# A change to a kernel

A Trainium2 kernel in Tile. Each change is traced through the code before it is run; then its result is given, and at the end why.

## The inputs

From the reference program:

~~~python
D_MODEL = 1024
BATCH = 1
SEQ = 1024
DEPTH = 1
N_MEM = 256
EPS = 1e-6
SSD_D_INNER = D_MODEL
SSD_HEAD_DIM = 64
SSD_HEADS = SSD_D_INNER // SSD_HEAD_DIM
SSD_GROUPS = 4
SSD_HEADS_PER_GROUP = SSD_HEADS // SSD_GROUPS
SSD_STATE = 128
SSD_CONV = 4
SSD_CHUNK = 128
SSD_CONV_DIM = SSD_D_INNER + 2 * SSD_GROUPS * SSD_STATE
DIL_PAIRS = ((128, 1), (512, 4), (2048, 16))
DIL_HEADS_PER_GROUP = 4
DIL_HEAD_DIM = 64
DIL_HEADS = len(DIL_PAIRS) * DIL_HEADS_PER_GROUP
DIL_WIDTH = DIL_HEADS * DIL_HEAD_DIM
DIL_OUT_WIDTH = DIL_HEADS_PER_GROUP * DIL_HEAD_DIM
MEM_HEADS = 4
MEM_HEAD_DIM = 192
MEM_WIDTH = MEM_HEADS * MEM_HEAD_DIM
ROPE_THETA = 500000.0
ROPE_FRACTION = 4
PEER_HEADS = 8
PEER_N_KEYS = 128
PEER_EXPERTS = PEER_N_KEYS * PEER_N_KEYS
PEER_QUERY_DIM = 256
PEER_TOPK = 16
PEER_BLOCK = 64
N_BRANCHES = 3
OFF_Z = 0
OFF_XBC = OFF_Z + SSD_D_INNER
OFF_DT = OFF_XBC + SSD_CONV_DIM
OFF_DQ = OFF_DT + SSD_HEADS
OFF_DK = OFF_DQ + DIL_WIDTH
F32 = jnp.float32
~~~

The reference program's inputs, by name, type and shape:

~~~text
x: float32 [1, 1024, 1024]
mem: float32 [1, 256, 1024]
positions: int32 [1, 1024]
norm_mix_w: float32 [1, 1024]
w_in: float32 [1, 1024, 9232]
ssd_conv_w: float32 [1, 4, 2048]
ssd_conv_b: float32 [1, 2048]
ssd_dt_bias: float32 [1, 16]
ssd_a_log: float32 [1, 16]
ssd_d: float32 [1, 16]
ssd_norm_w: float32 [1, 1024]
dil_q_norm_w: float32 [1, 64]
dil_k_norm_w: float32 [1, 64]
mem_norm_w: float32 [1, 1024]
w_mem_kv: float32 [1, 1024, 1536]
mem_q_norm_w: float32 [1, 192]
mem_k_norm_w: float32 [1, 192]
w_ssd_br: float32 [1, 1024, 1024]
w_dil_br: float32 [1, 256, 1024]
w_mem_br: float32 [1, 768, 1024]
w_out: float32 [1, 1024, 1024]
norm_ffn_w: float32 [1, 1024]
peer_w_query: float32 [1, 1024, 2048]
peer_sub_keys: float32 [1, 8, 2, 128, 128]
peer_down: float32 [1, 16384, 1024]
peer_up: float32 [1, 16384, 1024]
~~~

## The kernel

This version passes the check below. Parts that the changes do not touch are left out, as marked.

~~~python
import math
from contextlib import ExitStack
import numpy as np
import concourse.bass as bass
import concourse.tile as tile
from concourse import mybir
from concourse._compat import with_exitstack
F32 = mybir.dt.float32
F32R = mybir.dt.float32r
I32 = mybir.dt.int32
U32 = mybir.dt.uint32
AF = mybir.ActivationFunctionType
ALU = mybir.AluOpType
AX = mybir.AxisListType
P = 128
D = 1024
S = 1024
HB = 512
NT = 4
NMEM = 256
EPS = 1e-6
OFF_Z = 0
OFF_XBC = 1024
OFF_DT = 3072
OFF_DQ = 3088
OFF_DK = OFF_DQ + 768
OFF_DV = OFF_DK + 768
OFF_MQ = OFF_DV + 768
OFF_GATE = OFF_MQ + 768
TOPK = 16
PAIRS = [(a, min(TOPK, TOPK // (a + 1))) for a in range(TOPK)]
NCAND = sum(n for _, n in PAIRS)
NEG = -1e30
SLAB = 528
C_ID, C_LE, C_GT, C_MCUR, C_MPREV, C_M3C, C_M3P, C_Q2 = 0, 128, 256, 384, 512, 640, 768, 896
C_SEL, C_INV = 1408, 1432
N_CST = 1440
K_ID, K_IOTA, N_KEEP = 0, 128, 256
V_MIX, V_FFN, V_MEM, V_SSD, V_CW, V_CB, V_D = 0, 8, 16, 24, 32, 96, 112
N_VEC = 120
R_DTB, R_ALOG, R_DQ, R_DK, R_MQ, R_MK = 0, 16, 32, 96, 160, 352
N_ROW = 544
# ... lines 43 to 50 left out
    c[:, C_MPREV:C_MPREV + P] = np.where(col >= row, 0.0, NEG)
    same = (row % 4) == (col % 4)
    c[:, C_M3C:C_M3C + P] = np.where(same & (col // 4 <= row // 4), 0.0, NEG)
    c[:, C_M3P:C_M3P + P] = np.where(same, 0.0, NEG)
    for r in range(4):
        for p in range(P):
            c[p, C_Q2 + r * P + 4 * (p % 32) + r] = 1.0
    for k in range(6):
        for p in range(P):
            c[p, C_SEL + k * 4 + (k * P + p) // 192] = 1.0
    c[:, C_INV:C_INV + 8] = np.exp(np.float32(-math.log(500000.0) * (2.0 / 16)) * np.arange(8, dtype=np.float32))
    keep = np.zeros((P, N_KEEP), np.float32)
    keep[:, K_ID:K_ID + P] = row == col
    keep[:, K_IOTA:K_IOTA + P] = col
    return c, keep
NA = 2
GATHERED = [t for t in range(8) if t % 4 < (4 - NA if t < 4 else NA)]
DENSE = [t for t in range(8) if t not in GATHERED]
ND = len(DENSE)
HEADS_A = [0, 1], [2, 3]
HEADS_B = [6, 7], [4, 5]
LAG = 6
AHEAD = 32
KEPT = 14
NSL = 21
URGENT = 300
EVAC = 300
G1, G2, G3, H1, H3, L1, L2, L3, WG = 2.2, 2.2, 2.2, 3.0, 2.0, 4.5, 4.5, 2.0, 6.0
POOLDOT = 300
ND_ROWS, NU_ROWS, PIN = 3, 3, 1
LOW = 0
NWR = 4
NWH = 3
NWORK = 14
GROUP = 4
WT = 16
@with_exitstack
def tile_hybrid_block(ctx: ExitStack, tc: tile.TileContext, keep_d, cst_d, vec_d, row_d, pos_d, xT_d, memT_d, w_in, w_mem_kv,
                      w_ssd_br, w_dil_br, w_mem_br, w_out, w_query, subk_d, down_d, up_d, downT_d, out, taps=None):
    nc = tc.nc
    count = [0]
    pe_us = [0.0]
    def pool(name, stack=ctx, space=None, side="left"):
        kw = {"space": space} if space else {}
        if space != bass.MemoryType.DRAM:
            kw.update(side=side, reuse_waits="tile")
        return stack.enter_context(tc.tile_pool(name=name, bufs=1, **kw))
    fixed = pool("fixed")
    gsmall = pool("gsmall")
    upool = pool("upool")
    wpool = pool("wpool")
    small = pool("small")
    rows4 = pool("rows4")
    dram = pool("dram", space=bass.MemoryType.DRAM)
    front_stack = ctx.enter_context(ExitStack())
    early_stack = front_stack.enter_context(ExitStack())
    ffix = pool("ffix", front_stack, side="right")
    fsmall = pool("fsmall", front_stack, side="right")
    slabs = pool("slabs", front_stack, side="right")
    psum = pool("psum", early_stack, space=bass.MemoryType.PSUM)
    psums = {"mm": (psum, 4), "s": (psum, 4)}
    def new(pl, shape, dt, tag, bufs):
        count[0] += 1
        return pl.tile(shape, dt, tag=tag, name=f"{tag}_{count[0]}", bufs=bufs)
    def slab(dt=F32, width=512):
        return new(slabs, [P, SLAB], dt, "slab", NSL)[:, :width]
    def work(dt=F32, width=512):
        return new(slabs, [P, SLAB], dt, "work", NWORK)[:, :width]
    def uslab(dt=F32, width=512):
        return new(upool, [P, 512], dt, "uslab", 16)[:, :width]
    def tiny(n, dt=F32, tag="tiny", bufs=12):
        return new(small, [P, 64], dt, tag, bufs)[:, :n]
    def tiny2(n, dt=F32, tag="tiny2", bufs=6):
        return new(fsmall if tag in ("tiny2", "dt") else small, [P, 128 if tag == "tiny2" else n], dt, tag, bufs)[:, :n]
    def gtiny(n, dt, tag, bufs):
        return new(gsmall, [P, n], dt, tag, bufs)[:, :n]
    def bank(tag):
        pl, bufs = psums[tag]
        return new(pl, [P, 512], F32, tag, bufs)
    def big_ps():
        return bank("mm")
    def ps():
        return bank("s")
    def cost(ap, rate):
        n = 1
        for x in ap.shape[1:]:
            n *= x
        pe_us[0] += rate * max(n, 64) / 2400.0
    def mm(o, lhsT, rhs, **kw):
        cost(o, 4 if rhs.dtype == F32 else 1)
        nc.tensor.matmul(o, lhsT, rhs, **kw)
    def tr(o, x, i):
        cost(o, 2)
        nc.tensor.transpose(o, x, i)
    def tap(name, index, ap):
        if taps and name in taps:
            nc.sync.dma_start(taps[name][index], ap)
    keep = fixed.tile([P, N_KEEP], F32, name="keep")
    nc.sync.dma_start(keep, keep_d)
    vec = fixed.tile([P, N_VEC], F32, name="vec")
# ... lines 151 to 153 left out
    cst = ffix.tile([P, N_CST], F32, name="cst")
    nc.sync.dma_start(cst, cst_d)
    row = ffix.tile([P, N_ROW], F32, name="row")
    nc.sync.dma_start(row, row_d.partition_broadcast(P))
    pos_i = ffix.tile([P, 8], I32, name="pos_i")
# ... lines 159 to 161 left out
    ones = ffix.tile([P, P], F32, name="ones")
    nc.gpsimd.memset(ones, 1.0)
    last_w = [None]
    def after_weights():
        return tc.issue_after(last_w[0].ins) if last_w[0] is not None else ExitStack()
    def par(*jobs):
        alive = {i: 0.0 for i in range(len(jobs))}
        got = [None] * len(jobs)
        while alive:
            i = min(alive, key=alive.get)
# ... lines 172 to 179 left out
    def some(gen, n):
        for _ in range(n):
            if next(gen, "end") == "end":
                return
            yield
    def chain(*gens):
        got = []
        for g in gens:
            got.append((yield from g))
        return got
    def rsqrt(src, n, mul, add):
        x = tiny(n)
        nc.vector.tensor_scalar(out=x, in0=src, scalar1=mul, scalar2=add, op0=ALU.mult, op1=ALU.add)
        i = tiny(n, I32)
        nc.vector.tensor_scalar(out=i, in0=x.bitcast(I32), scalar1=1, scalar2=None, op0=ALU.logical_shift_right)
        y = tiny(n)
        nc.vector.tensor_scalar(out=y.bitcast(I32), in0=i, scalar1=-1.0, scalar2=float(0x5F3759DF), op0=ALU.mult, op1=ALU.add)
        t = tiny(n)
        for _ in range(3):
            nc.vector.scalar_tensor_tensor(t, y, -0.5, y, op0=ALU.mult, op1=ALU.mult)
            nc.vector.tensor_tensor(out=t, in0=t, in1=x, op=ALU.mult)
            nc.vector.scalar_tensor_tensor(y, t, 1.5, y, op0=ALU.add, op1=ALU.mult)
        return y
    def split(src, hi, lo):
        nc.scalar.copy(hi, src)
        nc.vector.tensor_tensor(out=lo, in0=src, in1=hi.bitcast(F32), op=ALU.subtract)
    def rms_bcast(chunks, ntile, inv_n, eps):
        w = ntile * P
        wide = ps()
        for k, c in enumerate(chunks):
            s = work(width=w)
            nc.scalar.activation(out=s, in_=c, func=AF.Square)
            mm(wide[0:1, 0:w], ones[:, 0:1], s, start=k == 0, stop=k == len(chunks) - 1)
        s = work(width=w)[0:1, :]
        nc.scalar.copy(s, wide[0:1, 0:w])
        ss = ps()
        for i in range(ntile):
            tr(ss[:, i:i + 1], s[:, i * P:(i + 1) * P], ident[0:1, 0:1])
        r = rsqrt(ss[:, 0:ntile], ntile, inv_n, eps)
        b = ps()
        for i in range(ntile):
            mm(b[:, i * P:(i + 1) * P], r[:, i:i + 1].to_broadcast([P, P]), ident, start=True, stop=True)
        return b[:, 0:w]
    def weight_block(w, cols, k0, nk):
        width = sum(n for _, n in cols)
        def block(dt, tag, bufs):
            return new(wpool, [P, 512], dt, tag, bufs)[:, 0:nk * width].rearrange("p (k c) -> p k c", k=nk)
        raw = block(F32, "wraw", NWR)
        at = 0
        for c0, n in cols:
            last_w[0] = nc.sync.dma_start(raw[:, :, at:at + n],
                                          w[k0 * P:(k0 + nk) * P, c0:c0 + n].rearrange("(k p) c -> p k c", p=P))
            at += n
        hi, lo = block(F32R, "whi", NWH), block(F32R, "wlo", NWH)
        with tc.high_priority(offset=URGENT):
            split(raw, hi, lo)
        return hi, lo
    def mm_feat(w, cols, nk, act, evac, before_last=None):
        starts = [c0 + at for c0, n in cols for at in range(0, n, P)]
        wide = 4 if psums["mm"][1] == 4 else 2
        for c0 in range(0, len(starts), wide):
            group = starts[c0:c0 + wide]
            now = []
            for x in group:
                if now and now[-1][0] + now[-1][1] == x:
                    now[-1] = (now[-1][0], now[-1][1] + P)
                else:
                    now.append((x, P))
            step = 4 // len(group)
            acc = [big_ps() for _ in group]
            for k0 in range(0, nk, step):
                hi, lo = weight_block(w, now, k0, step)
                for c in range(len(group)):
                    for k in range(step):
                        ah, al = act[k0 + k]
                        first, last = k0 + k == 0, k0 + k == nk - 1
                        h, l = hi[:, k, c * P:(c + 1) * P], lo[:, k, c * P:(c + 1) * P]
                        mm(acc[c], h, ah, start=first, stop=False)
                        mm(acc[c], h, al, start=False, stop=False)
                        mm(acc[c], l, ah, start=False, stop=last)
                yield
                if before_last and k0 + 2 * step == nk:
                    before_last()
            for c in range(len(group)):
                with tc.high_priority(offset=EVAC):
                    evac(c0 + c, acc[c])
    def mm_tok(w, cols, nk, act, pick, ntile, evac):
# ... lines 267 to 269 left out
        for k0 in range(0, nk, step):
            hi, lo = weight_block(w, cols, k0, step)
            for i in range(ntile):
                for k in range(step):
                    ah, al = pick(act[k0 + k][0], i), pick(act[k0 + k][1], i)
                    first, last = k0 + k == 0, k0 + k == nk - 1
                    o = acc[i // per][:, i % per, :]
                    mm(o, ah, hi[:, k, :], start=first and i % per == 0, stop=False, skip_group_check=True)
                    mm(o, ah, lo[:, k, :], start=False, stop=False, skip_group_check=True)
                    mm(o, al, hi[:, k, :], start=False, stop=last, skip_group_check=True)
            yield
        for n in range(ntile // per):
            with tc.high_priority(offset=EVAC):
                evac(n, acc[n])
    def natural(ap, i):
        return ap[:, i * P:(i + 1) * P]
    def by4(ap, i):
        return ap[:, i:HB:4]
    picks = [natural, by4, by4]
    cos16 = ffix.tile([P, 8, 16], F32, name="cos16")
    sin16 = ffix.tile([P, 8, 16], F32, name="sin16")
# ... lines 291 to 293 left out
    a3 = ang.rearrange("p (t f) -> p t f", f=8)
    nc.vector.tensor_copy(a3, cst[:, C_INV:C_INV + 8].unsqueeze(1).to_broadcast([P, 8, 8]))
    nc.vector.tensor_tensor(out=a3, in0=a3, in1=pos_f.unsqueeze(2).to_broadcast([P, 8, 8]), op=ALU.mult)
    turns = tiny(64)
    nc.vector.tensor_scalar(out=turns, in0=ang, scalar1=1.0 / (2 * math.pi), scalar2=12582912.0, op0=ALU.mult, op1=ALU.add)
    nc.vector.tensor_scalar(out=turns, in0=turns, scalar1=12582912.0, scalar2=None, op0=ALU.subtract)
    c1 = 6.28125
    c2 = 0.00193500518798828125
# ... lines 302 to 307 left out
    PI = 3.1415925
    for src, dst, at in ((quarter, cos16, 0), (ang, sin16, 8)):
        nc.vector.tensor_scalar(out=src, in0=src, scalar1=PI, scalar2=-PI, op0=ALU.min, op1=ALU.max)
        nc.scalar.activation(out=dst[:, :, at:at + 8], in_=src.rearrange("p (t f) -> p t f", f=8), func=AF.Sin)
    nc.vector.tensor_copy(cos16[:, :, 8:16], cos16[:, :, 0:8])
    nc.vector.tensor_scalar(out=sin16[:, :, 0:8], in0=sin16[:, :, 8:16], scalar1=-1.0, scalar2=None, op0=ALU.mult)
    cw = ffix.tile([P, 80], F32, name="cw")
    nc.vector.tensor_scalar(out=cw, in0=vec[:, V_CW:V_CW + 80], scalar1=0.5, scalar2=None, op0=ALU.mult)
    a_neg = ffix.tile([P, 16], F32, name="a_neg")
    nc.scalar.activation(out=a_neg, in_=row[:, R_ALOG:R_ALOG + 16], func=AF.Exp)
    nc.vector.tensor_scalar(out=a_neg, in0=a_neg, scalar1=-1.0, scalar2=None, op0=ALU.mult)
    mqk = ffix.tile([P, 192], F32, name="mqk")
    nc.vector.tensor_tensor(out=mqk, in0=row[:, R_MQ:R_MQ + 192], in1=row[:, R_MK:R_MK + 192], op=ALU.mult)
    halo = ffix.tile([P, 16, 3], F32, name="halo")
    state = ffix.tile([P, 4, 256], F32, name="state")
    nc.gpsimd.memset(halo, 0.0)
    nc.gpsimd.memset(state, 0.0)
    def norm_u(src_d, t0, width, vcol):
        xs = []
        for k in range(8):
            x = slab(width=width)
            with after_weights():
                nc.sync.dma_start(x, src_d[k * P:(k + 1) * P, t0:t0 + width])
            xs.append(x)
        b = rms_bcast(xs, width // P, 1.0 / D, EPS)
        for k in range(8):
            nc.vector.scalar_tensor_tensor(xs[k], xs[k], vec[:, vcol + k:vcol + k + 1], b, op0=ALU.mult, op1=ALU.mult)
        return xs
    def split_u(xs):
        u = []
        for x in xs:
            hi, lo = uslab(F32R), uslab(F32R)
            split(x, hi, lo)
            u.append((hi, lo))
        return u
    y_park = dram.tile([2, 16, P, HB], F32, name="y_park")
    Y_AT = [0, 8, 10]
    Y_N = [8, 2, 6]
    W_BR = [w_ssd_br, w_dil_br, w_mem_br]
    def park_y(hf, b, k, y):
        nc.sync.dma_start(y_park[hf, Y_AT[b] + k], y)
    def gated(hf, u, q, b, merged):
        gate = [None] * 4
        def take_gate(c, p):
            gate[c] = slab()
            nc.scalar.activation(out=gate[c], in_=p, func=AF.Tanh, scale=0.5)
        def take_branch(c, p):
            if merged[4 * q + c] is None:
                merged[4 * q + c] = gate[c]
                nc.vector.scalar_tensor_tensor(gate[c], gate[c], 1.0, p, op0=ALU.add, op1=ALU.mult)
            else:
                nc.vector.scalar_tensor_tensor(gate[c], gate[c], 1.0, p, op0=ALU.add, op1=ALU.mult)
                m = merged[4 * q + c]
                nc.gpsimd.tensor_tensor(out=m, in0=m, in1=gate[c], op=ALU.add)
# ... lines 362 to 365 left out
        def __init__(self, n, chunk, loads=True):
            self.n, self.chunk, self.loads = n, chunk, loads
            self.raw, self.done = {}, {}
        def fetch(self, k):
            if k < self.n and k not in self.raw:
                self.raw[k] = slab()
                with after_weights():
                    nc.sync.dma_start(self.raw[k], self.chunk(k))
        def prepare(self, k=0):
            if k < self.n and k not in self.done:
                if self.loads:
                    self.fetch(k)
                hi, lo = slab(F32R), slab(F32R)
                split(self.raw[k] if self.loads else self.chunk(k), hi, lo)
                self.done[k] = hi, lo
                if self.loads:
                    self.fetch(k + 1)
                    self.fetch(k + 2)
        def __getitem__(self, k):
            self.prepare(k)
            self.prepare(k + 1)
            return self.done[k]
    def ssd_dt(hf, u):
        raw = new(wpool, [P, 128], F32, "wdt", 1)
# ... lines 390 to 462 left out
        def take_z(c, pst):
            sz[c] = slab()
            nc.scalar.activation(out=sz[c], in_=pst, func=AF.Tanh, scale=0.5)
            nc.vector.scalar_tensor_tensor(sz[c], sz[c], 1.0, pst, op0=ALU.add, op1=ALU.mult)
        yield from mm_feat(w_in, [(OFF_Z + 256 * g, 256)], 8, u, take_z)
        return xbc, sz
    def ssd_scan(hf, g, dts, proj):
# ... lines 470 to 472 left out
        for c in range(NT):
# ... lines 474 to 481 left out
            nc.vector.tensor_tensor(out=xd[:, 0:256].rearrange("p (h d) -> p h d", h=4), in0=tp[:, 0:256].rearrange("p (h d) -> p h d", h=4),
                                    in1=dt[:, hs].unsqueeze(2).to_broadcast([P, 4, 64]), op=ALU.mult)
            nc.vector.tensor_tensor(out=xd[:, 256:512].rearrange("p (h d) -> p h d", h=4), in0=xd[:, 0:256].rearrange("p (h d) -> p h d", h=4),
                                    in1=dec[:, hs].unsqueeze(2).to_broadcast([P, 4, 64]), op=ALU.mult)
            btok = new(fsmall, [P, 256], F32, "btok", 2)
            nc.scalar.copy(btok[:, 0:128], tp[:, 256:384])
            G = work()
            G3 = G.rearrange("p (h s) -> p h s", h=4)
            nc.gpsimd.tensor_tensor(out=G3, in0=le.unsqueeze(1).to_broadcast([P, 4, P]),
                                    in1=da[:, hs].unsqueeze(2).to_broadcast([P, 4, P]), op=ALU.mult)
            sg = ps()
            mm(sg, gt, G, start=True, stop=True)
            L = work()
            nc.scalar.activation(out=L, in_=sg, func=AF.Exp)
            nc.vector.tensor_tensor(out=btok[:, 128:256], in0=tp[:, 384:512], in1=le, op=ALU.mult)
            L3 = L.rearrange("p (h s) -> p h s", h=4)
            nc.vector.tensor_tensor(out=L3, in0=L3, in1=btok[:, 128:256].unsqueeze(1).to_broadcast([P, 4, P]), op=ALU.mult)
            yp = ps()
            mm(yp[:, 256:512], cT[:, cols], state[:, g, :], start=True, stop=True, skip_group_check=True)
            for h in range(4):
                mm(yp[:, h * 64:(h + 1) * 64], L3[:, h, :], xd[:, h * 64:(h + 1) * 64], start=True, stop=True, skip_group_check=True)
            yt = G[:, 0:256]
            nc.vector.tensor_tensor(out=yt.rearrange("p (h d) -> p h d", h=4), in0=yp[:, 256:512].rearrange("p (h d) -> p h d", h=4),
                                    in1=dec[:, 128 + c * 16 + 4 * g:128 + c * 16 + 4 * g + 4].unsqueeze(2).to_broadcast([P, 4, 64]), op=ALU.mult)
            nc.vector.tensor_tensor(out=yt, in0=yt, in1=yp[:, 0:256], op=ALU.add)
            sp = ps()
# ... lines 508 to 511 left out
            tot = dec[:, 64 + c * 16 + 4 * g:64 + c * 16 + 4 * g + 4]
            nc.gpsimd.tensor_tensor(out=st3, in0=st3, in1=tot.unsqueeze(2).to_broadcast([P, 4, 64]), op=ALU.mult)
            nc.vector.tensor_tensor(out=state[:, g, :], in0=state[:, g, :], in1=sp[:, 0:256], op=ALU.add)
            for q in range(2):
# ... lines 516 to 521 left out
        for q in range(2):
            nc.vector.scalar_tensor_tensor(y[q], y[q], vec[:, V_SSD + 2 * g + q:V_SSD + 2 * g + q + 1], b, op0=ALU.mult, op1=ALU.mult)
            tap("yssd", (slice((2 * g + q) * P, (2 * g + q + 1) * P), slice(hf * HB, hf * HB + HB)), y[q])
            park_y(hf, 0, 2 * g + q, y[q])
    kv = {}
    kv_park = dram.tile([3, P, 4, 512], F32, name="kv_park")
    def dil_project(hf, u, g):
        qk = [None] * NT
        ss = tiny(32)
        def take_qk(i, pst):
            qk[i] = slab()
            nc.scalar.copy(qk[i], pst[:, 0, :])
            sq = slab()
            nc.scalar.activation(out=sq, in_=pst[:, 0, :], func=AF.Square)
            nc.vector.tensor_reduce(out=ss[:, i * 8:(i + 1) * 8], in_=sq.rearrange("p (h d) -> p h d", d=64), axis=AX.X, op=ALU.add)
        yield from mm_tok(w_in, [(OFF_DQ + 256 * g, 256), (OFF_DK + 256 * g, 256)], 8, u, natural, NT, take_qk)
        r = rsqrt(ss, 32, 1.0 / 64, EPS)
        for i in range(NT):
            q3 = qk[i].rearrange("p (h d) -> p h d", d=64)
            nc.vector.tensor_tensor(out=q3, in0=q3, in1=r[:, i * 8:(i + 1) * 8].unsqueeze(2).to_broadcast([P, 8, 64]), op=ALU.mult)
            for j, rr in ((0, R_DQ), (1, R_DK)):
                nc.gpsimd.tensor_tensor(out=q3[:, 4 * j:4 * j + 4, :], in0=q3[:, 4 * j:4 * j + 4, :],
                                        in1=row[:, rr:rr + 64].unsqueeze(1).to_broadcast([P, 4, 64]), op=ALU.mult)
            a = tiny2(128).rearrange("p (h d) -> p h d", d=16)
            b = tiny2(128).rearrange("p (h d) -> p h d", d=16)
            tt = hf * NT + i
            nc.gpsimd.tensor_tensor(out=b[:, :, 0:8], in0=q3[:, :, 8:16], in1=sin16[:, tt, 0:8].unsqueeze(1).to_broadcast([P, 8, 8]), op=ALU.mult)
            nc.gpsimd.tensor_tensor(out=b[:, :, 8:16], in0=q3[:, :, 0:8], in1=sin16[:, tt, 8:16].unsqueeze(1).to_broadcast([P, 8, 8]), op=ALU.mult)
            nc.vector.tensor_tensor(out=a, in0=q3[:, :, 0:16], in1=cos16[:, tt, :].unsqueeze(1).to_broadcast([P, 8, 16]), op=ALU.mult)
            nc.vector.tensor_tensor(out=q3[:, :, 0:16], in0=a, in1=b, op=ALU.add)
        vs = [slab(), slab()]
        def take_v(n, pst):
            nc.scalar.copy(vs[n], pst)
        yield from mm_tok(w_in, [(OFF_DV + 256 * g, 256)], 8, u, picks[g], NT, take_v)
        qkT = []
        for ch in range(4):
            tp = ps()
            for i in range(NT):
                tr(tp[:, i * P:(i + 1) * P], qk[i][:, ch * P:(ch + 1) * P], ident)
            dst = slab()
            nc.scalar.copy(dst, tp)
            qkT.append(dst)
            yield
        for i in range(NT):
            kv[hf, g, i] = ([picks[g](k, i) for k in qkT[2:4]], vs[i // 2][:, (i % 2) * 256:(i % 2) * 256 + 256])
        if hf == 0:
            if g:
                for n, t in enumerate(qkT[2:4] + vs):
                    nc.sync.dma_start(kv_park[g, :, n, :], t)
            else:
                for n in range(2):
                    nc.sync.dma_start(kv_park[0, :, 0, n * P:(n + 1) * P], kv[0, 0, NT - 1][0][n])
                nc.sync.dma_start(kv_park[0, :, 0, 256:512], kv[0, 0, NT - 1][1])
        return qkT[0:2]
    def kv_load(g):
        ts = []
        for n in range(4 if g else 1):
            t = slab()
            with after_weights():
                nc.sync.dma_start(t, kv_park[g, :, n, :])
            ts.append(t)
        if g == 0:
            kv[0, 0, "last"] = ([ts[0][:, 0:128], ts[0][:, 128:256]], ts[0][:, 256:512])
        else:
            for i in range(NT):
                kv[0, g, i] = ([picks[g](k, i) for k in ts[0:2]], ts[2 + i // 2][:, (i % 2) * 256:(i % 2) * 256 + 256])
    def unit(hf, g, i, qT, st):
        blocks = [kv[hf, g, i]]
        if g == 0:
            if i > 0:
                blocks.append(kv[hf, g, i - 1])
            elif hf > 0:
                blocks.append(kv[0, 0, "last"])
        elif hf > 0:
            blocks.append(kv[hf - 1, g, i])
        nb = len(blocks)
        nk = nb * P
        mask = cst[:, (C_M3C if g == 2 else C_MCUR):][:, 0:nk]
        pr = [work(), work()]
        nm = tiny(4)
        for hp in range(2):
            sp = ps()
            rows = slice(64 * hp, 64 * hp + 64)
            for hh in range(2):
                for n, (kT, _) in enumerate(blocks):
                    mm(sp[:, hh * 256 + n * P:hh * 256 + (n + 1) * P], picks[g](qT[hh], i)[rows], kT[hh][rows], start=True, stop=True)
            for hh in range(2):
                h = 2 * hh + hp
# ... lines 610 to 638 left out
        for s, o, eng in ((a, 0, nc.vector), (b, 4, nc.gpsimd)):
# ... lines 640 to 646 left out
    def states():
        two = [work(width=528), work(width=528)]
        return [two[i // 2][:, (i % 2) * 264:(i % 2) * 264 + 264] for i in range(NT)]
    def dil_units(hf, g, qT, other):
        if hf:
            kv_load(g)
        st = states()
        for i in range(NT):
            unit(hf, g, i, qT, st[i])
            if other:
                join(other[i], st[i])
            yield
        return other or st
    def dil_order(st1):
        nat = states()
        for n in range(NT):
            pp = ps()
            for r in range(4):
                mm(pp[:, 0:264], cst[32 * n:32 * n + 32, C_Q2 + r * P:C_Q2 + (r + 1) * P], st1[r][32 * n:32 * n + 32, :],
                   start=r == 0, stop=r == 3, tile_position=(32 * n, 0))
            nc.scalar.copy(nat[n], pp[:, 0:264])
        return nat
# ... lines 669 to 689 left out
    mem_park = dram.tile([2, 3, P, 512], F32, name="mem_park")
# ... lines 691 to 700 left out
            def take_v(i, pst):
                nc.scalar.copy(s[1][:, 256:512] if i == 0 else s[2][:, 0:256], pst[:, 0, 0:256])
                nc.scalar.copy(s[2][:, 256 + i * P:256 + (i + 1) * P], pst[:, 0, 256:384])
            def take_k(i, pst):
                nc.scalar.copy(mk[i][:, 0:384], pst[:, 0, :])
# ... lines 706 to 725 left out
    PIECES = [[(0, 0, 128, 0), (1, 0, 64, 128)], [(2, 0, 128, 256), (1, 64, 64, 192)]]
# ... lines 727 to 737 left out
        def take(c, pst):
            qm[c] = slab()
            nc.scalar.copy(qm[c], pst)
            sq = slab()
            nc.scalar.activation(out=sq, in_=qm[c], func=AF.Square)
            at = C_SEL + 4 * (3 * j + c) + 2 * j
            mm(wide[0:2, :], cst[:, at:at + 2], sq, start=c == 0, stop=c == 2)
# ... lines 745 to 801 left out
    h_park = dram.tile([S, D], F32, name="h_park")
    hn_park = dram.tile([S, D], F32, name="hn_park")
    hnT_park = dram.tile([8, P, NA * P], F32, name="hnT_park")
# ... lines 805 to 808 left out
            def take(c, pst):
                k = 4 * q + c
                h[k] = slab()
                with after_weights():
                    nc.sync.dma_start(h[k], xT_d[k * P:(k + 1) * P, t0:t0 + HB])
                nc.vector.scalar_tensor_tensor(h[k], pst, 0.5, h[k], op0=ALU.mult, op1=ALU.add)
                tap("h", (slice(k * P, (k + 1) * P), slice(t0, t0 + HB)), h[k])
            yield from mm_feat(w_out, [(q * 512, 512)], 8, Splitter(8, lambda k: merged[k], False), take)
        def park(chunks, dst, tiles):
            for i in tiles:
                for q in range(2):
                    tp = ps()
                    for c in range(4):
                        tr(tp[:, c * P:(c + 1) * P], chunks[4 * q + c][:, i * P:(i + 1) * P], ident)
                    s = work()
                    nc.scalar.copy(s, tp)
                    nc.sync.dma_start(dst[t0 + i * P:t0 + (i + 1) * P, q * 512:(q + 1) * 512], s)
                yield
        b = rms_bcast(h, NT, 1.0 / D, EPS)
        hn = []
# ... lines 829 to 839 left out
        yield from park(hs, hn_park, [i for i in range(NT) if hf * NT + i in GATHERED])
        yield from park(h, h_park, range(NT))
        return hn
    def top16(x, v, ix):
        nc.vector.max(out=v[:, 0:8], in_=x)
        nc.vector.max_index(out=ix[:, 0:8], in_max=v[:, 0:8], in_values=x)
        nc.vector.match_replace(out=x, in_to_replace=v[:, 0:8], in_values=x, imm_value=-3e38)
        nc.vector.max(out=v[:, 8:16], in_=x)
        nc.vector.max_index(out=ix[:, 8:16], in_max=v[:, 8:16], in_values=x)
# ... lines 849 to 886 left out
    sc_park = dram.tile([8, 4, P, 512], F32, name="sc_park")
    scored = set()
    def route(hf, hn, aside):
        def project(qd):
            qT = [None] * 4
            def take(c, pst):
                qT[c] = slab()
                nc.scalar.copy(qT[c], pst)
            sk = slab()
            with after_weights():
                nc.sync.dma_start(sk, subk_d[:, qd * 512:(qd + 1) * 512])
            yield from mm_feat(w_query, [(qd * 512, 512)], 8, hn, take)
            return qT, sk
        def scores(qd, got):
            qT, sk = got
            for i in range(NT):
                sp = ps()
                for c in range(4):
                    mm(sp[:, c * P:(c + 1) * P], qT[c][:, i * P:(i + 1) * P], sk[:, c * P:(c + 1) * P], start=True, stop=True)
                sc = slab()
                nc.scalar.copy(sc, sp)
                nc.sync.dma_start(sc_park[hf * NT + i, qd], sc)
                scored.add((hf * NT + i, qd))
                yield
        got = yield from project(0)
        for qd in range(4):
            if qd == 1:
                aside()
            if qd < 3:
                _, got = yield from par((scores(qd, got), NT), (project(qd + 1), 8))
            else:
                yield from scores(qd, got)
    def heads(first, later):
        found = {}
        for tt, qd in [(t, q) for q in range(4) for t in first] + [(t, q) for t in later for q in range(4)]:
            while (tt, qd) not in scored:
                yield IDLE
            if qd == 0:
# ... lines 925 to 927 left out
            for _ in two_heads(qd, sc, *found[tt]):
                yield paces["heads" if tt in first else "later"]
            if qd == 3:
                expert, gate = found[tt][0], softmax_of(tt, *found[tt])
                if tt in GATHERED:
                    queue.append((tt, *slots_for_gather(expert, gate)))
                else:
                    routed[tt] = expert, gate
    def softmax_of(tt, expert, top):
        t3 = top.rearrange("p (h k) -> p h k", h=8)
        gate = gtiny(P, F32, "gate", 4)
        g3 = gate.rearrange("p (h k) -> p h k", h=8)
        nc.vector.tensor_tensor(out=g3, in0=t3, in1=t3[:, :, 0:1].to_broadcast([P, 8, 16]), op=ALU.subtract)
        nc.scalar.activation(out=gate, in_=gate, func=AF.Exp)
        s = tiny(8)
        nc.vector.tensor_reduce(out=s, in_=g3, axis=AX.X, op=ALU.add)
        nc.vector.reciprocal(s, s)
        nc.vector.tensor_tensor(out=g3, in0=g3, in1=s.unsqueeze(2).to_broadcast([P, 8, 16]), op=ALU.mult)
        tap("expert", (slice(tt * P, (tt + 1) * P),), expert)
        tap("gate", (slice(tt * P, (tt + 1) * P),), gate)
        return gate
    def slots_for_gather(expert, gate):
        ids = gtiny(2 * P, I32, "ids", 3)
        nc.vector.tensor_copy(ids[:, 0:128], expert)
        tp = ps()
        tr(tp[:, 0:128], expert, ident)
        nc.vector.tensor_copy(ids[:, 128:256], tp[:, 0:128])
        return ids, gate
    zpad = [rows4.tile([P, 4, 4, 32], F32, name=f"zpad{i}") for i in range(2)]
    for z in zpad:
        nc.gpsimd.memset(z, 0.0)
    def row4(tag, bufs):
        return new(rows4, [P, D], F32, tag, bufs)
    def pinned(ins):
        if PIN:
            tc.keep_in_program_order(ins)
    def dots(tt, ids, gate):
        tok = slice(tt * P, (tt + 1) * P)
        hn = row4("rowd", ND_ROWS + 1)
        nc.sync.dma_start(hn, hn_park[tok, :])
        act = gtiny(P, F32, "act", 2)
        late = []
        def dot(j, r):
            for i, x in late:
                pinned(nc.scalar.activation(out=x, in_=x, func=AF.Copy, accum_out=act[:, i:i + 1]))
            late.clear()
            if tt < NT and j % POOLDOT == POOLDOT - 1:
                pinned(nc.gpsimd.tensor_tensor(out=r, in0=r, in1=hn, op=ALU.mult))
                late.append((j, r))
            else:
                pinned(nc.vector.tensor_tensor_reduce(out=r, in0=r, in1=hn, scale=1.0, scalar=0.0, op0=ALU.mult, op1=ALU.add,
                                                      accum_out=act[:, j:j + 1]))
        rows = []
        for j in range(128):
            r = row4("rowd", ND_ROWS + 1)
            nc.gpsimd.indirect_dma_start(out=r, out_offset=None, in_=down_d,
                                         in_offset=bass.IndirectOffsetOnAxis(ap=ids[:, j:j + 1], axis=0))
            rows.append((j, r))
            if len(rows) == ND_ROWS:
                dot(*rows.pop(0))
            yield
        for x in rows:
            dot(*x)
        for i, x in late:
            nc.scalar.activation(out=x, in_=x, func=AF.Copy, accum_out=act[:, i:i + 1])
        coef = gtiny(P, F32, "coef", 2)
        nc.scalar.activation(out=coef, in_=act, func=AF.Gelu)
        nc.vector.tensor_tensor(out=coef, in0=coef, in1=gate, op=ALU.mult)
        tap("coef", (tok,), coef)
        tp = ps()
        tr(tp[:, 0:128], coef, ident)
        cT = gtiny(P, F32, "coefT", 2)
        nc.vector.tensor_copy(cT, tp[:, 0:128])
        ready.append((tt, ids, cT))
    def ups(tt, ids, cT):
        tok = slice(tt * P, (tt + 1) * P)
        c3 = cT.rearrange("p (q j) -> p q j", q=4)
        up = new(up_pool[0], [P, D], F32, "up", 1)
        rows = []
        def diagonal(q, s):
            at = 32 * q + 4 * s
            return zpad[s % 2].rearrange("p j q c -> p (j q c)")[:, at:at + 3 * 129 + 1:129]
        def add(s, jj, q, r):
            if jj == 0 and q == 0:
                for p in range(4):
                    nc.gpsimd.memset(diagonal(p, (s - 2) % 8), 0.0)
                for p in range(4):
                    nc.vector.tensor_copy(diagonal(p, s), c3[:, p, 4 * s:4 * s + 4])
            for hh in range(2):
                x = nc.tensor.matmul(up[32 * q:32 * q + 32, hh * 512:(hh + 1) * 512], zpad[s % 2][:, jj, q, :], r[:, hh * 512:(hh + 1) * 512],
                                     start=s == 0 and jj == 0, stop=s == 7 and jj == 3, tile_position=(0, 32 * q), skip_group_check=True)
                if hh == 0:
                    pinned(x)
            pe_us[0] += 0.41
        for s in range(8):
            for jj in range(4):
                for q in range(4):
                    t = 32 * q + 4 * s + jj
                    r = row4("rowu", NU_ROWS)
                    nc.gpsimd.indirect_dma_start(out=r, out_offset=None, in_=up_d,
                                                 in_offset=bass.IndirectOffsetOnAxis(ap=ids[:, 128 + t:129 + t], axis=0))
                    rows.append((s, jj, q, r))
                    if len(rows) == NU_ROWS:
                        add(*rows.pop(0))
                    yield
        for x in rows:
            add(*x)
        h = row4("rowu", NU_ROWS)
        nc.sync.dma_start(h, h_park[tok, :])
        nc.vector.tensor_tensor(out=h, in0=h, in1=up, op=ALU.add)
        nc.sync.dma_start(out[tok, :], h)
    NB = ND * P // WT
    w_park = dram.tile([NB, P, P, WT], F32, name="w_park")
    def gates_of(d, expert, gate, alloc, ps, hot, stage_of):
        t, slots = alloc(), alloc()
        ei = gtiny(P, I32, "ei", 1)
        nc.vector.tensor_copy(ei, expert)
        nc.vector.tensor_scalar(out=ei, in0=ei, scalar1=7, scalar2=None, op0=ALU.logical_shift_right)
        nc.vector.tensor_copy(t[:, 0:128], ei)
        nc.vector.scalar_tensor_tensor(t[:, 128:256], t[:, 0:128], -128.0, expert, op0=ALU.mult, op1=ALU.add)
        nc.scalar.copy(t[:, 256:384].bitcast(F32R), gate)
        nc.vector.tensor_tensor(out=t[:, 384:512], in0=gate, in1=t[:, 256:384], op=ALU.subtract)
        tp = ps()
        for n in range(4):
            tr(tp[:, n * P:(n + 1) * P], t[:, n * P:(n + 1) * P], ident)
        nc.scalar.copy(slots, tp)
        yield
        sl = slots.rearrange("p (n t) -> p n t", n=4)
        iota4 = iota.unsqueeze(1).to_broadcast([P, 4, P])
        for b in range(P // WT):
            stage = stage_of(b)
            for t4 in range(WT // 4):
                t0 = b * WT + t4 * 4
                def of(n):
                    return sl[:, n, t0:t0 + 4].unsqueeze(2).to_broadcast([P, 4, P])
                o2, oh, ol = (hot(n).rearrange("p (t c) -> p t c", t=4) for n in range(3))
                nc.vector.tensor_tensor(out=o2, in0=iota4, in1=of(1), op=ALU.is_equal)
                nc.vector.tensor_tensor(out=oh, in0=iota4, in1=of(0), op=ALU.is_equal)
                nc.gpsimd.tensor_tensor(out=ol, in0=oh.bitcast(F32), in1=of(3), op=ALU.mult)
                for tq in range(4):
                    nc.scalar.activation(out=oh[:, tq, :], in_=oh[:, tq, :].bitcast(F32), func=AF.Copy, scale=sl[:, 2, t0 + tq:t0 + tq + 1])
# ... lines 1069 to 1078 left out
    def dense(hn, dpool):
        NW = ND * P
        def dslab(dt=F32):
            return new(dpool, [P, NW], dt, "coef", 16)
        acc = []
        for n, tt in enumerate(DENSE):
# ... lines 1085 to 1088 left out
        for k in range(8):
            x = dslab()[:, 0:NA * P]
            with after_weights():
                nc.sync.dma_start(x, hnT_park[k])
            split(x, hn[k][0][:, 0:NA * P], hn[k][1][:, 0:NA * P])
        def hidden(c):
            p = ps()[:, 0:NW]
            for k0 in (0, 4):
                raw = new(wpool, [P, 512], F32, "wraw", NWR)
                last_w[0] = nc.sync.dma_start(raw.rearrange("p (k e) -> p k e", k=4), downT_d[c][:, k0:k0 + 4, :])
                hi, lo = new(wpool, [P, 512], F32R, "whi", NWH), new(wpool, [P, 512], F32R, "wlo", NWH)
                split(raw, hi, lo)
                for k in range(4):
                    ah, al = hn[k0 + k]
                    h, l = natural(hi, k), natural(lo, k)
                    mm(p, h, ah, start=k0 + k == 0, stop=False)
                    mm(p, h, al, start=False, stop=False)
                    mm(p, l, ah, start=False, stop=k0 + k == 7)
            g = dslab() if LAG < c < KEPT else new(dpool, [P, NW], F32, "g", LAG + 1)
            nc.scalar.activation(out=g, in_=p, func=AF.Gelu)
            if KEPT <= c < AHEAD:
                nc.sync.dma_start(g_park[c], g)
            return g
        def parked(c):
            g = new(dpool, [P, NW], F32, "g", LAG + 1)
            nc.sync.dma_start(g, g_park[c])
            return g
        ahead = {}
        g_park = dram.tile([P, P, NW], F32, name="g_park")
        def begin():
            for c in [*range(LAG + 1, AHEAD), *range(LAG + 1)]:
                g = hidden(c)
                if c < KEPT:
                    ahead[c] = g
                yield
        def gates():
# ... lines 1125 to 1127 left out
            def hot(n):
                step[0] += n == 0
                return hots[:, 3 * (step[0] % 2) + n, :]
            for d, tt in enumerate(DENSE):
                if tt >= NT:
                    while tt not in routed:
                        next(sides[-1][0])
                        yield
                    yield from gates_of(d, *routed[tt], dslab, big_ps, hot, lambda b: [(0, P, stages[:, b % 2])])
        paces.update(gather=G3, heads=H3, later=L3)
        yield from par((gates(), 66), (begin(), AHEAD))
        wbig = [None]
        def product(c):
            g = ahead.pop(c)
            if c % 8 == 0:
                wbig[0] = new(dpool, [P, NB, 8, WT], F32, "wbig", 2)
                last_w[0] = nc.sync.dma_start(wbig[0], w_park[:, :, c:c + 8, :].rearrange("b p c t -> p b c t"))
            g3 = g.rearrange("p (b t) -> p b t", t=WT)
            nc.vector.tensor_tensor(out=g3, in0=g3, in1=wbig[0][:, :, c % 8, :], op=ALU.mult)
            hi, lo = dslab(F32R), dslab(F32R)
            split(g, hi, lo)
            return hi, lo
        for c0 in range(0, P, GROUP):
            coef = [None] * GROUP
            for dh in range(2):
                o = [big_ps() for _ in range(ND)]
                for j in range(GROUP):
                    c = c0 + j
                    if dh == 0:
                        if KEPT <= c + LAG < P:
                            ahead[c + LAG] = (parked if c + LAG < AHEAD else hidden)(c + LAG)
                        coef[j] = product(c)
                    raw = new(wpool, [P, 512], F32, "wraw", NWR)
                    last_w[0] = nc.sync.dma_start(raw, up_d[c * P:(c + 1) * P, dh * 512:(dh + 1) * 512])
                    hi = new(wpool, [P, 512], F32R, "whi", NWH)
                    lo = new(wpool, [P, 512], F32R, "wlo", NWH)
                    split(raw, hi, lo)
                    ch, cl = coef[j]
                    for n in range(ND):
                        mm(o[n], natural(ch, n), hi, start=j == 0, stop=False)
                        mm(o[n], natural(ch, n), lo, start=False, stop=False)
                        mm(o[n], natural(cl, n), hi, start=False, stop=j == GROUP - 1)
                    yield
                for n in range(ND):
                    a = acc[n][:, dh * 512:(dh + 1) * 512]
                    nc.vector.tensor_tensor(out=a, in0=a, in1=o[n], op=ALU.add)
        for n, tt in enumerate(DENSE):
            nc.sync.dma_start(out[tt * P:(tt + 1) * P, :], acc[n])
    def ssd(hf, u, last):
        dts, proj = yield from chain(ssd_dt(hf, u), ssd_proj(hf, u, 0))
        for g in range(4):
            beside = (ssd_proj(hf, u, g + 1), 12) if g < 3 else last
            _, proj = yield from par((ssd_scan(hf, g, dts, proj), 4), beside)
        return proj
    def attend(hf, u, mp):
        _, mp = yield from par((mem_units(hf, 0, mp), 6), (mem_proj(hf, u, 1), 8))
        _, q1 = yield from par((mem_units(hf, 1, mp), 6), (dil_project(hf, u, 1), 16))
        st, q2 = yield from par((dil_units(hf, 1, q1, None), 4), (dil_project(hf, u, 2), 16))
        _, q0 = yield from par((dil_units(hf, 2, q2, st), 4), (dil_project(hf, u, 0), 16))
        return q0, dil_order(st)
    def front(hf, u, before):
        merged = [None] * 8
        mp = (yield from ssd(hf, u, (chain(*before, mem_proj(hf, u, 0)), 8 + 34 * len(before))))[-1]
        q0, nat = yield from attend(hf, u, mp)
        yield from par((dil_close(hf, q0, nat), 4), (gated(hf, u, 0, 0, merged), 16))
        if hf:
            early.append(early_gates())
            paces.update(gather=G2, later=L2)
            sides.append([early[0], pe_us[0]])
        for q, b in ((0, 2), (0, 1), (1, 0), (1, 2), (1, 1)):
            yield from gated(hf, u, q, b, merged)
        kv.clear()
        return merged
    queue, ready, routed = [], [], {}
    paces = {}
    IDLE = 1.0
    sides = []
    def early_gates():
        def stage_of(b):
            return [(32 * k, 32, work().rearrange("p (c t) -> p c t", t=WT)) for k in range(4)]
        for d, tt in enumerate(DENSE):
            if tt < NT:
                while tt not in routed:
                    yield IDLE
                for _ in gates_of(d, *routed[tt], work, ps, lambda n: work(F32R), stage_of):
                    yield paces["gates"]
    def gathers():
        works = [(queue, dots, []), (ready, ups, [])]
        while True:
            idle = True
            for todo, job, now in works:
                if not now and todo and (job is dots or up_pool):
                    now.append(job(*todo.pop(0)))
                if now:
                    idle = False
                    if next(now[0], "end") == "end":
                        now.pop()
                    yield paces["gather"]
            if idle:
                yield IDLE
    def main():
        u = split_u(norm_u(xT_d, 0, HB, V_MIX))
        merged = yield from front(0, u, [mem_prepare()])
        del u
        hn = yield from close(0, merged)
        xs = []
        paces.update(gather=G1, heads=H1, later=L1, gates=WG)
        sides.append([heads(*HEADS_A), pe_us[0]])
        yield from route(0, hn, lambda: xs.extend(norm_u(xT_d, HB, HB, V_MIX)))
        del hn
        sides.append([gathers(), pe_us[0]])
        u = split_u(xs)
        early_stack.close()
        later = pool("later_ps", front_stack, space=bass.MemoryType.PSUM)
        psums.update(mm=(later, 4), s=(later, 2))
        up_pool.append(pool("up_pool", space=bass.MemoryType.PSUM, side="right"))
        merged = yield from front(1, u, [])
        del u, xs
        hn = yield from close(1, merged)
        while len(routed) < NA:
            next(sides[0][0])
        for _ in early[0]:
            pass
        sides.append([heads(*HEADS_B), pe_us[0]])
        yield from route(1, hn, lambda: None)
        front_stack.close()
        last = pool("last_ps", space=bass.MemoryType.PSUM)
        psums.update(mm=(last, 4), s=(last, 2))
        yield from dense(hn, pool("dpool", side="right"))
    up_pool, early = [], []
    for _ in main():
# ... lines 1259 to 1267 left out
    while busy:
        busy = any([next(side[0], IDLE) != IDLE for side in sides]) or queue or ready
def _layout(inp):
    def f(a):
        return np.ascontiguousarray(a)
    def per(v, n):
        return np.asarray(v).reshape(n, P).T
    cst, keep = shape_constants()
    vec = np.concatenate(
        [per(inp["norm_mix_w"][0], 8), per(inp["norm_ffn_w"][0], 8), per(inp["mem_norm_w"][0], 8), per(inp["ssd_norm_w"][0], 8),
         np.asarray(inp["ssd_conv_w"][0]).reshape(4, 16, P).transpose(2, 1, 0).reshape(P, 64), per(inp["ssd_conv_b"][0], 16),
         per(np.repeat(np.asarray(inp["ssd_d"][0]), 64), 8)], axis=1)
    rows = np.concatenate([np.asarray(inp[n][0]) for n in
                           ("ssd_dt_bias", "ssd_a_log", "dil_q_norm_w", "dil_k_norm_w", "mem_q_norm_w", "mem_k_norm_w")])
    down = np.asarray(inp["peer_down"][0])
# ... lines 1283 to 1291 left out
def kernel(**inputs):
# ... lines 1293 to 1296 left out
    for name, a in _layout(inputs).items():
        arrays[f"in_{name}_dram"] = a
        args.append(nc.dram_tensor(f"in_{name}_dram", a.shape, mybir.dt.from_np(a.dtype), kind="ExternalInput").ap())
    args.append(nc.dram_tensor("out_0_dram", (S, D), F32, kind="ExternalOutput").ap())
# ... lines 1301 to 1305 left out
~~~

## The check

Each version is built for the chip and then run in the instruction-level simulator with its race detector on. The run must end, and the outputs must be finite and agree with the reference within bounds. A version can fail by a data race, a semaphore race, a deadlock, NaN or inf, wrong values, a read of memory that it has not written, or a refusal by the build. The simulator fills memory that was never written with NaN and refuses most reads of bytes that still belong to an earlier tile. Tile gives a tile its slot at its first write; tiles of one tag take their slots in the order in which the code first writes them, while other ready work may be reordered; a deadlock over slots is found when the kernel is built.

## Change 1, to the kernel above

~~~diff
--- before.py
+++ after.py
@@ -69,14 +69,16 @@
 ND = len(DENSE)
 HEADS_A = [0, 1], [2, 3]
 HEADS_B = [6, 7], [4, 5]
-LAG = 6
+LAG = 5
 AHEAD = 32
 KEPT = 14
 NSL = 21
 URGENT = 300
 EVAC = 300
-G1, G2, G3, H1, H3, L1, L2, L3, WG = 2.2, 2.2, 2.2, 3.0, 2.0, 4.5, 4.5, 2.0, 6.0
+G1, G2, G3, G4, H1, H3, L1, L2, L3, WG = 2.2, 2.2, 2.2, 1.8, 3.0, 2.0, 4.5, 4.5, 2.0, 6.0
 POOLDOT = 300
+SPOOL = 3000
+ND_BUFS, NU_BUFS = 4, 3
 ND_ROWS, NU_ROWS, PIN = 3, 3, 1
 LOW = 0
 NWR = 4
@@ -89,6 +91,7 @@
                       w_ssd_br, w_dil_br, w_mem_br, w_out, w_query, subk_d, down_d, up_d, downT_d, out, taps=None):
     nc = tc.nc
     count = [0]
+    blocks = [0]
     pe_us = [0.0]
     def pool(name, stack=ctx, space=None, side="left"):
         kw = {"space": space} if space else {}
@@ -200,9 +203,9 @@
             nc.vector.tensor_tensor(out=t, in0=t, in1=x, op=ALU.mult)
             nc.vector.scalar_tensor_tensor(y, t, 1.5, y, op0=ALU.add, op1=ALU.mult)
         return y
-    def split(src, hi, lo):
+    def split(src, hi, lo, eng=None):
         nc.scalar.copy(hi, src)
-        nc.vector.tensor_tensor(out=lo, in0=src, in1=hi.bitcast(F32), op=ALU.subtract)
+        (eng or nc.vector).tensor_tensor(out=lo, in0=src, in1=hi.bitcast(F32), op=ALU.subtract)
     def rms_bcast(chunks, ntile, inv_n, eps):
         w = ntile * P
         wide = ps()
@@ -232,7 +235,8 @@
             at += n
         hi, lo = block(F32R, "whi", NWH), block(F32R, "wlo", NWH)
         with tc.high_priority(offset=URGENT):
-            split(raw, hi, lo)
+            blocks[0] += 1
+            split(raw, hi, lo, nc.gpsimd if blocks[0] % SPOOL == 0 else None)
         return hi, lo
     def mm_feat(w, cols, nk, act, evac, before_last=None):
         starts = [c0 + at for c0, n in cols for at in range(0, n, P)]
@@ -540,13 +544,13 @@
             q3 = qk[i].rearrange("p (h d) -> p h d", d=64)
             nc.vector.tensor_tensor(out=q3, in0=q3, in1=r[:, i * 8:(i + 1) * 8].unsqueeze(2).to_broadcast([P, 8, 64]), op=ALU.mult)
             for j, rr in ((0, R_DQ), (1, R_DK)):
-                nc.gpsimd.tensor_tensor(out=q3[:, 4 * j:4 * j + 4, :], in0=q3[:, 4 * j:4 * j + 4, :],
+                nc.vector.tensor_tensor(out=q3[:, 4 * j:4 * j + 4, :], in0=q3[:, 4 * j:4 * j + 4, :],
                                         in1=row[:, rr:rr + 64].unsqueeze(1).to_broadcast([P, 4, 64]), op=ALU.mult)
             a = tiny2(128).rearrange("p (h d) -> p h d", d=16)
             b = tiny2(128).rearrange("p (h d) -> p h d", d=16)
             tt = hf * NT + i
-            nc.gpsimd.tensor_tensor(out=b[:, :, 0:8], in0=q3[:, :, 8:16], in1=sin16[:, tt, 0:8].unsqueeze(1).to_broadcast([P, 8, 8]), op=ALU.mult)
-            nc.gpsimd.tensor_tensor(out=b[:, :, 8:16], in0=q3[:, :, 0:8], in1=sin16[:, tt, 8:16].unsqueeze(1).to_broadcast([P, 8, 8]), op=ALU.mult)
+            nc.vector.tensor_tensor(out=b[:, :, 0:8], in0=q3[:, :, 8:16], in1=sin16[:, tt, 0:8].unsqueeze(1).to_broadcast([P, 8, 8]), op=ALU.mult)
+            nc.vector.tensor_tensor(out=b[:, :, 8:16], in0=q3[:, :, 0:8], in1=sin16[:, tt, 8:16].unsqueeze(1).to_broadcast([P, 8, 8]), op=ALU.mult)
             nc.vector.tensor_tensor(out=a, in0=q3[:, :, 0:16], in1=cos16[:, tt, :].unsqueeze(1).to_broadcast([P, 8, 16]), op=ALU.mult)
             nc.vector.tensor_tensor(out=q3[:, :, 0:16], in0=a, in1=b, op=ALU.add)
         vs = [slab(), slab()]
@@ -963,7 +967,7 @@
             tc.keep_in_program_order(ins)
     def dots(tt, ids, gate):
         tok = slice(tt * P, (tt + 1) * P)
-        hn = row4("rowd", ND_ROWS + 1)
+        hn = row4("rowd", ND_BUFS)
         nc.sync.dma_start(hn, hn_park[tok, :])
         act = gtiny(P, F32, "act", 2)
         late = []
@@ -979,7 +983,7 @@
                                                       accum_out=act[:, j:j + 1]))
         rows = []
         for j in range(128):
-            r = row4("rowd", ND_ROWS + 1)
+            r = row4("rowd", ND_BUFS)
             nc.gpsimd.indirect_dma_start(out=r, out_offset=None, in_=down_d,
                                          in_offset=bass.IndirectOffsetOnAxis(ap=ids[:, j:j + 1], axis=0))
             rows.append((j, r))
@@ -999,6 +1003,9 @@
         cT = gtiny(P, F32, "coefT", 2)
         nc.vector.tensor_copy(cT, tp[:, 0:128])
         ready.append((tt, ids, cT))
+        dots_left.remove(tt)
+        if not dots_left:
+            paces["gather"] = G4
     def ups(tt, ids, cT):
         tok = slice(tt * P, (tt + 1) * P)
         c3 = cT.rearrange("p (q j) -> p q j", q=4)
@@ -1023,16 +1030,17 @@
             for jj in range(4):
                 for q in range(4):
                     t = 32 * q + 4 * s + jj
-                    r = row4("rowu", NU_ROWS)
+                    extra = not dots_left and t % 2
+                    r = row4("rowd", ND_BUFS) if extra else row4("rowu", NU_BUFS)
                     nc.gpsimd.indirect_dma_start(out=r, out_offset=None, in_=up_d,
                                                  in_offset=bass.IndirectOffsetOnAxis(ap=ids[:, 128 + t:129 + t], axis=0))
                     rows.append((s, jj, q, r))
-                    if len(rows) == NU_ROWS:
+                    if len(rows) == (NU_ROWS if dots_left else 2 * NU_ROWS):
                         add(*rows.pop(0))
                     yield
         for x in rows:
             add(*x)
-        h = row4("rowu", NU_ROWS)
+        h = row4("rowu", NU_BUFS)
         nc.sync.dma_start(h, h_park[tok, :])
         nc.vector.tensor_tensor(out=h, in0=h, in1=up, op=ALU.add)
         nc.sync.dma_start(out[tok, :], h)
@@ -1199,6 +1207,7 @@
         kv.clear()
         return merged
     queue, ready, routed = [], [], {}
+    dots_left = list(GATHERED)
     paces = {}
     IDLE = 1.0
     sides = []
~~~

### Trace

1. The hunks, in order.
   - Constants: `LAG` 6→5. It sets tag "g" to `LAG + 1` = 6 slots and moves one chunk into tag "coef" (16 slots). New names are G4, SPOOL, ND_BUFS = 4 and NU_BUFS = 3.
   - `blocks = [0]`: a Python counter.
   - `split(..., eng=None)`: a choice of engine for the subtraction.
   - `weight_block`: counts its calls and picks GpSimd on every 3000th.
   - `dil_project`: three products move from GpSimd to VectorE (slab, row, sin16, tiny2).
   - `dots`: the "rowd" count is spelled `ND_BUFS`. After a tile, `dots_left` shrinks and the pace may become 1.8.
   - `ups`: after the last dots, rows with odd t use tag "rowd" and the window grows from 3 to 6. `h` takes "rowu" with `NU_BUFS`.
   - `dots_left = list(GATHERED)`.

2. LAG: are all chunks produced before `product` pops them?
   - `for c in [*range(LAG + 1, AHEAD), *range(LAG + 1)]` gives 6..31 and then 0..5, which is 32 trips and matches the `AHEAD` weight in `par`.
   - `if c < KEPT: ahead[c] = g` keeps 0..13.
   - Chunks 14..31 go to `g_park`, since `KEPT <= c < AHEAD`.
   - In the product loop, c = 9 gives c + LAG = 14 and `parked(14)`. c = 26 gives 31, the last parked one. c = 27 gives `hidden(32)`. c = 122 gives 127.
   - Every key 0..127 is set before its pop, and every parked read has its store in `begin`.

3. LAG: does tag "g" with 6 slots hold what is live?
   - In `begin`, chunks 14..31 are each released after their store. Then 0..5 take six slots and stay.
   - They are popped at c = 0..5. The next "g" tile is 14, at c = 9.
   - At c = 14, `ahead[19]` is made before `product(14)`, so 14..19 are live: six tiles in six slots.
   - At c = 15, tile 20 needs the slot of 14. Its last readers, the `split(g, hi, lo)` of product(14), stand earlier in the code.
   - The same holds up to c = 122. It closes exactly at the limit.

4. LAG: does tag "coef" with 16 slots still suffice?
   - `dslab() if LAG < c < KEPT` now covers 6..13, eight tiles where there were seven.
   - During `par`, `gates_of` adds `t` and `slots` for tiles 6 and 7: at most 8 + 4 = 12. The eight `x` tiles before it are released by their splits.
   - Group c0 = 0: four products hold `hi` and `lo` through both `dh` trips, so 8 + 8 = 16, exactly full.
   - Group 4: product(4) reuses slots of group 0, whose last matmuls (dh = 1) are earlier in the code. At product(6) there are 8 chunks + 4 + 2 = 14, at product(7) 7 + 8 = 15. The total falls from there.
   - Could `acc` or `hots` share the tag in the left-out lines? `acc[n][:, dh * 512:(dh + 1) * 512]` needs 1024 columns and `hots[:, 3 * (...) + n, :]` needs six planes. Neither fits a 512-wide dslab. The lines that allocate them are left out, and nothing is assumed beyond that.
   - No slot wait points forward here.

5. `blocks`: does `unit` clobber it? `blocks = [kv[hf, g, i]]` is a local of `unit`, so the closure in `weight_block` keeps the outer list. Per 512 columns at nk = 8 there are eight calls, so the run has some hundreds, and `% 3000` is never zero. Even at zero, GpSimd would read and write SBUF tiles only, so the PSUM ban does not apply.

6. `dil_project`: the operands are whole-partition SBUF tiles starting at partition 0. The Trainium skill's Vector page makes the hang depend on two SBUF inputs starting in different quadrants. Both start in quadrant 0 here. `b` is still first written before `a`, and the readers follow in the same dataflow. The values are the same products.

7. `dots`: `ND_BUFS` = 4 equals the old `ND_ROWS + 1`, so `hn` plus three rows still fit. `dots_left.remove(tt)` runs once per tile in [0, 1, 4, 5], because only members of `GATHERED` enter `queue`. The list is bound before `main()` is driven. Later `paces.update` calls may replace G4, which only affects how work is interleaved.

8. `ups`: which tag does each row get? t = 32q + 4s + jj, so t % 2 is jj % 2 and the tags do not alternate row by row. With `dots_left` empty, a fresh tile takes U U U U (jj = 0), D D D D (jj = 1), U U U U, D D D D, per s. The window is 6: `add` first runs after the sixth append.
   - Trips: r0, r1 and r2 take the three "rowu" slots. r3 is a fourth "rowu" while r0 has no reader yet in the code. r4 and r5 are "rowd", and then `add(r0)` is written.
   - So r3's gather must wait for the release of r0, and that release depends on an instruction later in the code. Is this a deadlock?

9. Follow the wait. r3's DMA waits for r0's matmuls. Those need r0's DMA (earlier), `zpad` and the "up" tile.
   - `add(r0)` also contains `nc.gpsimd.memset(diagonal(...), 0.0)` and a VectorE copy into the diagonal. The memset sits on the engine that issues the gathers and is written after r3, r4 and r5. It would be caught behind r3 if GpSimd were held to code order.
   - What holds order? `pinned(x)` is applied to the first-half matmuls only. In `dots` it also covers the VectorE and GpSimd arithmetic, but `dots` is over by then. Gathers and memsets are not pinned.
   - Tile gives r3 its slot at its first write. While that write lacks a slot, other ready work may go first. The memset's inputs are ready, so memset, copy and the two matmuls can run, r0 is released, and r3 gets its slot.
   - The rule "first written in code order" binds r3 only against other "rowu" tiles. r4 and r5 are another tag.
   - The pinned matmuls keep order r0, r1, r2, r3, and none of the first three needs r3. There is no cycle.

10. Middle and last trips.
   - s = 4, jj = 2: after the append of q = 3 the window is D D U U U U, again one "rowu" too many. The fourth waits for the first of its four, whose matmul needs only its own data and the two D rows' matmuls before it. No cycle.
   - "rowd" has four slots for runs of four. The next D run reuses slots whose adds are already written or independent of it.
   - End: the remaining five rows are added, then `h` takes a "rowu" slot. All "rowu" readers stand before it.

11. The switch in the middle of an `ups`: `dots_left` becomes empty inside another generator. The window then holds at most two rows, so it climbs through 3, 4 and 5 to the equality at 6 and never skips it. The list never refills. Extra "rowd" tiles are made only after the last `dots` has traced all its rows, so no later `dots` competes for them.

12. Is the accumulation altered? Rows are popped in the same order, and `start=s == 0 and jj == 0` and `stop=s == 7 and jj == 3` are unchanged. The `zpad` memset of s − 2 is still written with the first add of s. The row tags hold equal [P, 1024] tiles, and each gather writes the tile its own matmul reads.

13. Weighing. "g" and "coef" are exactly full but never wait forward. The riskiest new access is the fourth "rowu" gather in a window of six over `NU_BUFS` = 3. Its wait resolves because r0's `add`, unpinned memset included, does not depend on it. Were GpSimd work held in code order, that would be a slot deadlock at build. On the printed lines, the forecast is that the version passes.

Verdict before the run: it passes the check (chance of passing: 75 in 100).

### Result

The version passed the check.

## Why change 1 passed

A near version deadlocked:

~~~text
DeadlockException: Deadlock detected!
Tile coef_5058_24602 (needed by I-24604, InstTensorTensor from kernel.py::205) is waiting for a slot of tag 'coef' of pool 'dpool' (bufs=16); all of that tag's slots are held by coef_4463_20661, coef_4480_20741, coef_4494_20834, coef_4511_20918, coef_4525_21006, coef_4542_21091, coef_4558_21189, coef_4573_21268, coef_4590_21366, coef_5039_24516, coef_5040_24517, coef_5045_24544, coef_5046_24545, coef_5051_24573, coef_5052_24574, coef_5057_24601.
[cut]
~~~

From that version to this one (the hunks that bear on the fault; 9 others are left out):

~~~diff
--- before.py
+++ after.py
@@ -70,13 +70,15 @@
 HEADS_A = [0, 1], [2, 3]
 HEADS_B = [6, 7], [4, 5]
-LAG = 4
+LAG = 5
 AHEAD = 32
 KEPT = 14
-NSL = 19
+NSL = 21
 URGENT = 300
 EVAC = 300
-G1, G2, G3, H1, H3, L1, L2, L3, WG = 2.2, 2.2, 2.2, 3.0, 2.0, 4.5, 4.5, 2.0, 6.0
+G1, G2, G3, G4, H1, H3, L1, L2, L3, WG = 2.2, 2.2, 2.2, 1.8, 3.0, 2.0, 4.5, 4.5, 2.0, 6.0
 POOLDOT = 300
-ND_ROWS, NU_ROWS, PIN = 4, 3, 1
+SPOOL = 3000
+ND_BUFS, NU_BUFS = 4, 3
+ND_ROWS, NU_ROWS, PIN = 3, 3, 1
 LOW = 0
 NWR = 4
~~~

The count that decides here is tag "coef" of `dpool`, 16 slots. `g = dslab() if LAG < c < KEPT` keeps chunks `LAG + 1` to 13 there until their own `product`, while `product` adds `hi` and `lo` for each of the four chunks of a group. All eight stay live through `dh = 1`, whose matmuls read `coef[j]` again.

With `LAG = 5` chunks 6 to 13 take eight slots, and 8 + 8 = 16 fit. The next group reuses slots whose last matmuls stand earlier.

The near version has `LAG = 4`: chunks 5 to 13 take nine, and 9 + 8 = 17. Its message shows this. The holders are nine older tiles, `coef_4463_20661` to `coef_4590_21366`, and seven newer ones, `coef_5039_24516` to `coef_5057_24601`. These are likely three `hi`/`lo` pairs and the fourth `hi`. The tile waiting, needed by an `InstTensorTensor`, is then the fourth `lo`, written by the subtraction in `split`. No older tile can be freed: chunk 5 is read only by `product(5)`, after the first group.

The deciding rule, a tile waits until a slot of its tag is free, comes from the message. `LAG = 5` keeps the count at the limit.

On a chip. No chip run of this version is shown, and a pass in the simulator leaves that open.

The trace in hindsight. The forecast was right. Step 4 decided it: eight chunks plus eight `hi`/`lo` tiles fill 16 slots at the first group, and the near version's 17th tile confirms how narrow that is. Step 13 ranked the fourth "rowu" gather as riskiest; the message puts the edge at "coef", which the trace had called exactly full. The pass settles for the build that the window of six over three "rowu" slots in steps 8 to 10 finds no deadlock. Step 4 left the allocation of `acc` and `hots` to left-out lines, and step 5's "some hundreds" is an estimate.

To carry over. When a look-ahead constant moves tiles between two tags, add up both tags at the fullest trip: tiles kept for later trips plus every tile of the current group that a second pass still reads.
